# A change to a kernel

A Trainium2 kernel in Tile for eight cores. Each change is traced through the code before it is run; then its result is given, and at the end why.

## The inputs

From the reference program:

~~~python
D_MODEL = 1024
BATCH = 1
SEQ = 2048
DEPTH = 1
N_MEM = 256
GRID_W = 64
HEAD_DIM = 128
D_MIX = 2 * D_MODEL
A_WIDTH = D_MIX // 2
A_HEADS = A_WIDTH // HEAD_DIM
A_KV_HEADS = A_HEADS // 4
A_GROUP = A_HEADS // A_KV_HEADS
A_KV_WIDTH = A_KV_HEADS * HEAD_DIM
Q_BLOCK = 128
ROPE_AXIS_DIM = HEAD_DIM // 2
ROPE_THETA = 10000.0
B_WIDTH = D_MIX // 4
B_HEADS = B_WIDTH // HEAD_DIM
B_QKV_WIDTH = 3 * B_WIDTH
N_DIR = 2
CONV_K = 5
CHUNK = 64
M_WIDTH = D_MIX // 4
M_HEADS = M_WIDTH // HEAD_DIM
IN_WIDTHS = (A_WIDTH, A_KV_WIDTH, A_KV_WIDTH, B_QKV_WIDTH, N_DIR * B_HEADS, N_DIR * B_HEADS, M_WIDTH, D_MIX)
IN_WIDTH = A_WIDTH + 2 * A_KV_WIDTH + B_QKV_WIDTH + 2 * N_DIR * B_HEADS + M_WIDTH + D_MIX
EPS = 1e-6
kernel_name = "hybrid_parallel_axialgqa_gdeltanet_memxattn"
_drawn_inputs = setup_float32
def setup_float32(seed: int = 0) -> dict:
    key = jax.random.key(0)
    ks = jax.random.split(key, 16)
    f32 = jnp.float32
    nrm = lambda k, shp: jax.random.normal(k, shp, f32)
    dt = jnp.exp(jax.random.uniform(ks[8], (DEPTH, N_DIR, B_HEADS), f32, np.log(1e-3), np.log(1e-1)))
    return {
        "x": nrm(ks[0], (BATCH, SEQ, D_MODEL)),
        "mem": nrm(ks[1], (BATCH, N_MEM, D_MODEL)),
        "norm_pre_w": 1.0 + 0.02 * nrm(ks[2], (DEPTH, D_MODEL)),
        "w_in": nrm(ks[3], (DEPTH, D_MODEL, IN_WIDTH)) * D_MODEL ** -0.5,
        "q_norm_w": 1.0 + 0.02 * nrm(ks[4], (DEPTH, HEAD_DIM)),
        "k_norm_w": 1.0 + 0.02 * nrm(ks[5], (DEPTH, HEAD_DIM)),
        "conv_w": nrm(ks[6], (DEPTH, CONV_K, B_QKV_WIDTH)) * CONV_K ** -0.5,
        "a_log": jnp.log(jax.random.uniform(ks[7], (DEPTH, N_DIR, B_HEADS), f32, 1.0, 16.0)),
        "dt_bias": dt + jnp.log(-jnp.expm1(-dt)),
        "delta_norm_w": 1.0 + 0.02 * nrm(ks[9], (DEPTH, HEAD_DIM)),
        "mem_norm_w": 1.0 + 0.02 * nrm(ks[10], (DEPTH, D_MODEL)),
        "w_mem_kv": nrm(ks[11], (DEPTH, D_MODEL, 2 * M_WIDTH)) * D_MODEL ** -0.5,
        "w_out": nrm(ks[12], (DEPTH, D_MIX, D_MODEL)) * D_MIX ** -0.5,
        "norm_post_w": 1.0 + 0.02 * nrm(ks[13], (DEPTH, D_MODEL)),
    }
def setup_float32(seed=0):
    import zlib
    import numpy as np
    out = dict(_drawn_inputs(seed))
    spreads = {}
    factors = {'q_norm_w': 8.0,
     'k_norm_w': 8.0,
     'delta_norm_w': 3.708,
     'mem_norm_w': 8.0,
     'norm_post_w': 3.878}
    for name, (base, spread) in spreads.items():
        noise = np.random.default_rng([zlib.crc32(name.encode()), seed]).standard_normal(out[name].shape)
        drawn = base * np.exp(spread * noise) if base else spread * noise
        out[name] = __import__('jax').numpy.asarray(drawn.astype(out[name].dtype))
    for name, factor in factors.items():
        out[name] = (out[name] * factor).astype(out[name].dtype)
    return out
def setup_inputs():
    return {k: jnp.asarray(v).astype(jnp.bfloat16) for k, v in setup_float32(0).items()}
~~~

## The kernel

This version passes the check below. Parts that the changes do not touch are left out, as marked.

~~~python
import math
import ml_dtypes
import numpy as np
import concourse.bass as bass
from concourse import mybir
BF = mybir.dt.bfloat16
F32 = mybir.dt.float32
U16 = mybir.dt.uint16
ACT = mybir.ActivationFunctionType
ALU = mybir.AluOpType
AX = mybir.AxisListType
PSUM = bass.MemoryType.PSUM
GROUP = [list(range(8))]
S = 2048
D = 1024
TOK = 256
NT = 16
EPS = 1e-6
ALL = ("core_a", "core_b", "hbm")
C_MNEG, C_ID, C_BD, C_M5, C_M5T, C_M6T, C_INC = (128 * i for i in range(7))
C_IST = 896
C_MST = 928
C_ROT = 1088
C_SEL = 1216
C_D = 1232
C_W = 1234
def input_shard_spec():
    return {
        "x": (None, ALL, None),
        "w_mem_kv": (None, None, ALL),
        "a_log": (None, "hbm", ("core_a", "core_b")),
        "dt_bias": (None, "hbm", ("core_a", "core_b")),
    }
def _dir_table():
    tab = np.zeros((2, 128, C_W), np.float32)
    r = np.arange(128)
    for d in range(2):
        t = tab[d]
        row, col = r[:, None], r[None, :]
        before = (row < col) if d == 0 else (row > col)
        upto = before | (row == col)
        t[:, C_MNEG : C_MNEG + 128] = np.where(upto, 0.0, -30000.0)
        t[:, C_ID : C_ID + 128] = np.eye(128)
        t[:, C_BD : C_BD + 128] = (row // 32) == (col // 32)
        after = (row > col) if d == 0 else (row < col)
        def lev(l):
            return after & ((row >> l) != (col >> l)) & ((row >> (l + 1)) == (col >> (l + 1)))
        t[:, C_M5 : C_M5 + 128] = lev(5)
        t[:, C_M5T : C_M5T + 128] = lev(5).T
        t[:, C_M6T : C_M6T + 128] = lev(6).T
        t[:, C_INC : C_INC + 128] = upto
        for p in range(128):
            t[p, C_IST + p % 32] = 1.0
        for l in range(5):
            m = lev(l)[:32, :32]
            t[:, C_MST + 32 * l : C_MST + 32 * (l + 1)] = np.tile(m, (4, 1))
        for i in range(128):
            q = (i % 64) // 32
            if q == 0:
                t[i + 32, C_ROT + i] = -1.0
            else:
                t[i - 32, C_ROT + i] = 1.0
        for p in range(64):
            t[p, C_SEL + p // 4] = 1.0
        t[:, C_D] = d
        t[:, C_D + 1] = 1 - d
    return tab.reshape(256, C_W).astype(ml_dtypes.bfloat16)
def _rope_table():
    inv = 10000.0 ** (-np.arange(0, 64, 2, dtype=np.float64) / 64)
    tok = np.arange(S)
    ang = np.zeros((128, S))
    for d in range(128):
        pos = tok // 64 if d < 64 else tok % 64
        ang[d] = pos * inv[d % 32]
    out = np.zeros((8, 128, 2, TOK), np.float32)
    for c in range(8):
        a = ang[:, c * TOK : (c + 1) * TOK]
        out[c, :, 0] = np.cos(a)
        out[c, :, 1] = np.sin(a)
    return out.reshape(1024, 2 * TOK)
def kernel(tc, ins, outs):
    nc = tc.nc
    out = outs[0]
    pe, ve, sc, gp, sy = nc.tensor, nc.vector, nc.scalar, nc.gpsimd, nc.sync
    lowp = nc.allow_low_precision(reason="bf16 operands, fp32 accumulation")
    lowp.__enter__()
    x, mem, w_in = ins["x"], ins["mem"], ins["w_in"]
    dirt = nc.inline_tensor(_dir_table(), name="dirtab")
    ropet = nc.inline_tensor(_rope_table(), name="ropetab")
    pid_s = sy.partition_id()
    dir_a = sc.partition_id() % 2
    dir_p = pe.partition_id() % 2
    import contextlib
    es = contextlib.ExitStack()
    P = es.enter_context(tc.tile_pool(name="main", bufs=1))
    W = es.enter_context(tc.tile_pool(name="wts", bufs=5))
    T2 = es.enter_context(tc.tile_pool(name="tmp2", bufs=2))
    T1 = es.enter_context(tc.tile_pool(name="tmp1", bufs=1))
    T3 = es.enter_context(tc.tile_pool(name="tmp3", bufs=3))
    PS = es.enter_context(tc.tile_pool(name="ps", bufs=2, space=PSUM))
    pa_open = tc.tile_pool(name="pa", bufs=4, space=PSUM)
    PD = pa_open.__enter__()
    def behind(inst, others):
        for o in others:
            tc.add_manual_dep(
                inst.ins, o.ins.name, mybir.DependencyInfo(mybir.DependencyClass.NoSync, mybir.DependencyReason.DATA), reason="activation table order"
            )
        return inst
    early_ln, silus, late_ln, sends, mids, soft = [], [], [], [], [], []
    def acc(name="s"):
        return PS.tile([128, 1024], F32, name=name, tag="s")
    def after(inst, other):
        tc.add_manual_dep(inst.ins, other.ins.name, mybir.DependencyInfo(mybir.DependencyClass.Sync, mybir.DependencyReason.DATA), reason="load behind exchange")
    def wload(col, tick=None):
        t = W.tile([128, 8, 512], BF, name="w", tag="w")
        ld = sy.dma_start(out=t[:], in_=w_in[0].rearrange("(k p) c -> p k c", p=128)[:, :, col : col + 512])
        if tick is not None:
            after(ld, tick)
        return t
    sc.preload_act_table_set("natural_log_exp_and_others")
    xt = P.tile([128, 2, D], BF, name="xt", tag="xt4")
    for t in range(2):
        sy.dma_start(out=xt[:, t, :], in_=x[0, t * 128 : (t + 1) * 128, :])
    cb = P.tile([128, C_W], BF, name="cb")
    sy.dma_start(out=cb[:], in_=dirt[bass.ds((pid_s % 2) * 128, 128), :])
    vec = P.tile([128, 64], BF, name="vec")
    V_PRE, V_MEM, V_Q, V_K, V_DN, V_AL, V_DT, V_CW = 0, 8, 16, 17, 18, 19, 20, 24
    sc.dma_start(out=vec[:, V_PRE : V_PRE + 8], in_=ins["norm_pre_w"][0].rearrange("(k p) -> p k", p=128))
    wab = P.tile([128, 8, 16], BF, name="wab")
    sc.dma_start(out=wab[:], in_=w_in[0].rearrange("(k p) c -> p k c", p=128)[:, :, 3072:3088])
    wq_b = wload(1536)
    sy.dma_start(out=vec[:, V_MEM : V_MEM + 8], in_=ins["mem_norm_w"][0].rearrange("(k p) -> p k", p=128))
    for nm, c in (("q_norm_w", V_Q), ("k_norm_w", V_K), ("delta_norm_w", V_DN)):
        sy.dma_start(out=vec[:, c : c + 1], in_=ins[nm][0].rearrange("(p o) -> p o", o=1))
    sy.dma_start(out=vec[:, V_AL : V_AL + 1], in_=ins["a_log"][0].to_broadcast([128, 1]))
    sy.dma_start(out=vec[:, V_DT : V_DT + 1], in_=ins["dt_bias"][0].to_broadcast([128, 1]))
    wk_b = wload(2048)
    wv_b = wload(2560)
    cwv = ins["conv_w"][0].rearrange("t (s c) -> s c t", s=3)
    for s in range(3):
        sy.dma_start(
            out=vec[:, V_CW + 5 * s : V_CW + 5 * (s + 1)],
            in_=cwv[s, bass.ds((pid_s // 2) * 128, 128), :],
        )
    w_kv = wload(1024)
    w_z = []
    vf = P.tile([128, 64], F32, name="vf")
    ident = cb[:, C_ID : C_ID + 128]
    ones_bf = P.tile([128, 128], BF, name="ones_bf")
    ve.memset(ones_bf[:], 1.0)
    ones_f = P.tile([128, 128], F32, name="ones_f")
    gp.memset(ones_f[:], 1.0)
    dflag = P.tile([128, 2], F32, name="dflag")
    incf = P.tile([128, 128], F32, name="incf")
    epst = P.tile([128, 1], F32, name="epst")
    gp.memset(epst[:], EPS)
    mhalf = P.tile([128, 1], F32, name="mhalf")
    gp.memset(mhalf[:], -0.5)
    qkvp = P.tile([128, 3, S + 4], BF, name="qkvp", tag="q12")
    ve.memset(qkvp[:, :, 0:2], 0.0)
    ve.memset(qkvp[:, :, S + 2 : S + 4], 0.0)
    with tc.manual_schedule(engines={mybir.EngineType.PE}):
        warm = P.tile([128, 512], BF, name="warm", tag="h4")
        gp.memset(warm[:], 0.0)
        pwarm = acc("pwarm")
        for i in range(14):
            pe.matmul(pwarm[:, 0:512], lhsT=warm[:, 0:128], rhs=warm[:], start=True, stop=True)
        def norm_transpose(src, vcol, name, pool, tag):
            junk = T1.tile([128, D], BF, name="junk", tag="junk")
            ss = P.tile([128, 2], F32, name=name + "ss")
            for t in range(2):
                behind(sc.activation(junk[:], src[:, t, :], ACT.Square, accum_out=ss[:, t : t + 1]), mids[:1])
            rs = P.tile([128, 2], F32, name=name + "rs")
            gp.tensor_scalar(out=rs[:], in0=ss[:], scalar1=1.0 / D, scalar2=EPS, op0=ALU.mult, op1=ALU.add)
            gp.tensor_tensor(out=rs[:], in0=rs[:], in1=mhalf[:].to_broadcast([128, 2]), op=ALU.pow)
            xs = P.tile([128, 2, D], BF, name=name + "xs", tag="xs4")
            for t in range(2):
                ve.tensor_scalar(out=xs[:, t, :], in0=src[:, t, :], scalar1=rs[:, t : t + 1], scalar2=None, op0=ALU.mult)
            ht = P.tile([128, 8, TOK], BF, name=name + "ht", tag="h4" if name == "x" else "mh4")
            for b in range(2):
                tr = pool.tile([128, 4, TOK], BF, name="trx", tag=tag)
                for j in range(4):
                    for t in range(2):
                        k = b * 4 + j
                        pe.transpose(tr[:, j, t * 128 : (t + 1) * 128], xs[:, t, k * 128 : (k + 1) * 128], ident)
                for j in range(4):
                    k = b * 4 + j
                    if b == 0:
                        ve.tensor_scalar(out=ht[:, k, :], in0=tr[:, j, :], scalar1=vf[:, vcol + k : vcol + k + 1], scalar2=None, op0=ALU.mult)
                    else:
                        sc.activation(ht[:, k, :], tr[:, j, :], ACT.Copy, scale=vf[:, vcol + k : vcol + k + 1])
            return ht
        ve.tensor_copy(out=vf[:, 0:8], in_=vec[:, 0:8])
        hT = norm_transpose(xt, V_PRE, "x", PD, "d")
        def proj_T(ps, w, wc, start_col):
            for k in range(8):
                mm = pe.matmul(ps[:, start_col : start_col + TOK], lhsT=w[:, k, wc : wc + 128], rhs=hT[:, k, :], start=(k == 0), stop=(k == 7))
            return mm
        send1 = P.tile([128, 8, 768], BF, name="send1", tag="s12")
        sendab = P.tile([128, 8, 4], F32, name="sendab")
        pab = PD.tile([128, 32], F32, name="pab", tag="d")
        for t in range(2):
            for k in range(8):
                pe.matmul(pab[:, t * 16 : t * 16 + 16], lhsT=hT[:, k, t * 128 : (t + 1) * 128], rhs=wab[:, k, :], start=(k == 0), stop=(k == 7))
        for t in range(2):
            for ab in range(2):
# ... lines 207 to 210 left out
        abr = P.tile([128, 8, 4], F32, name="abr")
        with tc.collective(replica_groups=GROUP, shared_outs=[abr[:]], sems=1) as cc:
            (rsem,) = cc.sems
            i1 = cc.remote_dma_broadcast_einops(abr[:], sendab[:], remote_sem=rsem, rearrange="R p S f -> S p R f")
            cc.wait_inc(rsem, i1, acquire=[abr[:]])
        def exchange(a, b, stream):
            with tc.collective(replica_groups=GROUP, shared_outs=[qkvp[:, a:b]], sems=1, stream=stream) as cc:
                (rsem,) = cc.sems
                i2 = cc.remote_dma_broadcast_einops(
                    qkvp[:, a:b, 2 : S + 2],
                    send1[:, :, a * TOK : b * TOK].rearrange("p S (s f) -> p S s f", s=b - a),
                    remote_sem=rsem,
                    rearrange="R p S s f -> S p s (R f)",
                )
                cc.wait_inc(rsem, i2, acquire=[qkvp[:, a:b]])
        for s, wt in enumerate((wq_b, wk_b, wv_b)):
            if s == 2:
# ... lines 228 to 231 left out
            for hp in range(2):
                dst = send1[:, hp * 4 : hp * 4 + 4, s * TOK : (s + 1) * TOK].rearrange("p (h d) f -> p h d f", d=2)
                src = ps[:, hp * 512 : hp * 512 + 512].rearrange("p (h f) -> p h f", h=2).unsqueeze(2).to_broadcast([128, 2, 2, TOK])
                if hp == 0:
                    sc.copy(dst, src)
                else:
                    sends.append(ve.tensor_copy(out=dst, in_=src))
        behind(ve.tensor_copy(out=vf[:, 8:21], in_=vec[:, 8:21]), sends[:2])
# ... lines 240 to 243 left out
        memt = P.tile([128, 2, D], BF, name="memt", tag="m4")
        after(sy.dma_start(out=memt[:], in_=mem[0].rearrange("(t p) d -> p t d", p=128)), sends[2])
        wm = P.tile([128, 8, 128], BF, name="wm")
        after(sy.dma_start(out=wm[:], in_=ins["w_mem_kv"][0].rearrange("(k p) c -> p k c", p=128)), sends[2])
        rope = P.tile([128, 2, TOK], F32, name="rope", tag="r2")
        after(sy.dma_start(out=rope[:], in_=ropet[bass.ds(pid_s * 128, 128), :].rearrange("p (a b) -> p a b", a=2)), sends[2])
        def rope_consts(vcol, scale, name):
            wv = vf[:, vcol : vcol + 1]
            cs = P.tile([128, TOK], BF, name=name + "c")
            ve.tensor_scalar(out=cs[:], in0=rope[:, 0, :], scalar1=wv, scalar2=scale, op0=ALU.mult, op1=ALU.mult)
            rt = P.tile([128, 128], BF, name=name + "r")
            ve.tensor_scalar(out=rt[:], in0=cb[:, C_ROT : C_ROT + 128], scalar1=wv, scalar2=None, op0=ALU.mult)
            sn = P.tile([128, TOK], BF, name=name + "s")
            ve.tensor_scalar(out=sn[:], in0=rope[:, 1, :], scalar1=scale, scalar2=None, op0=ALU.mult)
            return cs, sn, rt
        rk_c = rope_consts(V_K, 1.0, "rk")
        rq_c = rope_consts(V_Q, 128.0**-0.5, "rq")
        def rope_raw(ps):
            raw = T2.tile([128, 512], BF, name="raw", tag="raw")
            ve.tensor_copy(out=raw[:], in_=ps)
            sq = T2.tile([128, 512], BF, name="sq", tag="sq")
            sc.activation(sq[:], ps, ACT.Square)
            return raw, sq
        def rope_norm(ps, prt, pss, consts, dst, en, early=None):
            cs, sn, rt = consts
            raw, sq = early or rope_raw(ps)
            pe.matmul(prt, lhsT=rt[:], rhs=raw[:], start=True, stop=True)
            pe.matmul(pss, lhsT=ones_bf[:], rhs=sq[:], start=True, stop=True)
            rb = T2.tile([128, 512], F32, name="rsb", tag="rsb")
            if en is ve:
                ve.tensor_scalar(out=rb[:], in0=pss, scalar1=1.0 / 128, scalar2=EPS, op0=ALU.mult, op1=ALU.add)
                ex = None
            else:
                behind(sc.activation(rb[:], pss, ACT.Ln, scale=1.0 / 128, bias=epst[:]), late_ln)
                ex = sc.activation(rb[:], rb[:], ACT.Exp, scale=-0.5)
            t1 = T2.tile([128, 512], F32, name="rt1", tag="rt1")
            v = lambda a: a.rearrange("p (h f) -> p h f", h=2)
            gp.tensor_tensor(out=v(t1[:]), in0=v(raw[:]), in1=cs[:].unsqueeze(1).to_broadcast([128, 2, TOK]), op=ALU.mult)
            t2 = T1.tile([128, 512], F32, name="rt2", tag="junk")
            ve.tensor_tensor(out=v(t2[:]), in0=v(prt), in1=sn[:].unsqueeze(1).to_broadcast([128, 2, TOK]), op=ALU.mult)
            gp.tensor_tensor(out=t1[:], in0=t1[:], in1=t2[:], op=ALU.add)
            if en is ve:
                return t1, rb
            en.tensor_tensor(out=dst, in0=t1[:], in1=rb[:], op=ALU.mult)
            return ex
        send2 = T2.tile([128, 1032], BF, name="send2", tag="pp")
        gp.memset(send2[:, 512:1032], 1.0)
# ... lines 291 to 298 left out
        def keys():
            return rope_norm(pk[:, 0:512], pk[:, 512:1024], pv[:, 512:1024], rk_c, send2[:, 0:512], ve)
        sendm = P.tile([128, 2, 130], BF, name="sendm")
        gp.memset(sendm[:], 1.0)
        abf = abr[:].rearrange("p r (t a) -> p a (r t)", a=2)
        abo = P.tile([128, 2, 16], F32, name="abo")
        abt = P.tile([128, 2, 16], F32, name="abt")
# ... lines 306 to 310 left out
        spx = P.tile([128, 2, 16], F32, name="spx")
        ve.tensor_scalar(out=spx[:, 0, :], in0=abo[:, 0, :], scalar1=vf[:, V_DT : V_DT + 1], scalar2=None, op0=ALU.add)
        ve.tensor_scalar(out=spx[:, 1, :], in0=abo[:, 1, :], scalar1=-1.0, scalar2=None, op0=ALU.mult)
        spa = P.tile([128, 2, 16], F32, name="spa")
# ... lines 315 to 318 left out
        eal = P.tile([128, 1], F32, name="eal")
        early_ln.append(sc.activation(eal[:], vf[:, V_AL : V_AL + 1], ACT.Exp))
        gt = P.tile([128, 16], F32, name="gt")
        ve.tensor_scalar(out=gt[:], in0=spa[:, 0, :], scalar1=eal[:], scalar2=-1.0, op0=ALU.mult, op1=ALU.mult)
        pg = PD.tile([128, 32], F32, name="pg", tag="d")
        pe.matmul(pg[:, 0:16], lhsT=incf[:], rhs=gt[:], start=True, stop=True)
        pe.matmul(pg[:, 16:32], lhsT=ones_f[:], rhs=gt[:], start=True, stop=True)
        gc = P.tile([128, 32], F32, name="gc")
        ve.tensor_copy(out=gc[:], in_=pg[:])
        dg = P.tile([128, 15, 128], BF, name="dg", tag="d4")
# ... lines 329 to 335 left out
        qs = P.tile([128, 3, S], BF, name="qs", tag="s12")
        slot_off = [(dir_a * (15 - 2 * t) + t) * 128 for t in range(NT)]
        def bank(i):
            return PD.tile([128, 2, 2, 128], F32, name="pc", tag="d")
# ... lines 340 to 350 left out
        sqd = P.tile([128, 2, S], BF, name="sqd", tag="e8")
        qk_silus = list(silus)
        qk_silus.append(behind(sc.activation(sqd[:, 1], qs[:, 1], ACT.Square), silus))
        cv = P.tile([128, 1024], F32, name="cv", tag="ge8")
        for a in range(5):
            src = qkvp[:, 2, a : a + 1024]
            wa = vf[:, V_CW + 10 + a : V_CW + 11 + a]
            if a == 0:
                behind(sc.activation(cv[:], src, ACT.Copy, scale=wa), qk_silus[:4])
            else:
                ve.scalar_tensor_tensor(out=cv[:], in0=src, scalar=wa, in1=cv[:], op0=ALU.mult, op1=ALU.add)
        for b in range(2):
# ... lines 363 to 374 left out
        for i in range(4):
            t = W.tile([128, 4, D], BF, name="w", tag="w")
            sy.dma_start(out=t[:], in_=ins["w_out"][0, i * 512 : (i + 1) * 512, :].rearrange("(k p) c -> p k c", p=128))
            w_o.append(t)
        npw = P.tile([128, D], BF, name="npw")
        sy.dma_start(out=npw[:], in_=ins["norm_post_w"][0:1, :].to_broadcast([128, D]))
        pqs = [acc("pq0")]
        for j in range(4):
# ... lines 383 to 388 left out
    kv = P.tile([128, 8, 1032], BF, name="kv")
    with tc.collective(replica_groups=GROUP, shared_outs=[kv[:]], sems=1, stream=1) as cc:
        (rsem,) = cc.sems
        i1 = cc.remote_dma_broadcast_einops(kv[:], send2[:], remote_sem=rsem, repeat="R p f -> S p R f")
        cc.wait_inc(rsem, i1, acquire=[kv[:]])
    pss = PD.tile([128, 32], F32, name="pss2", tag="d")
    ve.tensor_tensor(out=sqd[:, 0], in0=qs[:, 0], in1=qs[:, 0], op=ALU.mult)
# ... lines 396 to 399 left out
    lnr = P.tile([128, 32], F32, name="lnr")
# ... lines 401 to 403 left out
    crr = P.tile([128, 3, 16], F32, name="crr")
# ... lines 405 to 408 left out
    scl = P.tile([128, 5, 16], F32, name="scl")
# ... lines 410 to 413 left out
    sce = P.tile([128, 5, 16], F32, name="sce")
    mids.append(sc.activation(sce[:], scl[:], ACT.Exp))
    kt_s, r2_s, kb_s, dc_s, bv_s = (sce[:, i, :] for i in range(5))
    r2b = P.tile([128, 16], BF, name="r2b")
    ve.tensor_copy(out=r2b[:], in_=r2_s)
    rows = P.tile([128, 3, 16, 4], BF, name="rows")
# ... lines 420 to 423 left out
    prw = PD.tile([64, 3, 128], BF, name="prw", tag="d")
    for i in range(3):
        pe.transpose(prw[:, i, :], rows[:, i].rearrange("p t f -> p (t f)"), ident)
    r12 = P.tile([128, 256], BF, name="r12")
    gp.memset(r12[:], 0.0)
    ve.tensor_copy(out=r12[0:64, :], in_=prw[:, 1:3, :].rearrange("p a b -> p (a b)"))
    ltx = P.tile([128, 16, 128], BF, name="ltx", tag="d4")
    lt0 = P.tile([128, 128], BF, name="lt0")
# ... lines 432 to 442 left out
    E = P.tile([128, 16, 2, 128], BF, name="E", tag="e8")
    GE = P.tile([128, 16, 2, 128], BF, name="GE", tag="ge8")
    for tp in range(8):
        pe_t = PD.tile([128, 2, 2, 128], F32, name="pet", tag="d")
        for j in range(2):
            t = tp * 2 + j
            dst = pe_t[:, j].rearrange("p a b -> p (a b)")
            pe.matmul(dst, lhsT=ltx[:, t, :], rhs=r12[:], start=True, stop=False)
            pe.matmul(pe_t[:, j], lhsT=ident, rhs=mneg2.unsqueeze(1).to_broadcast([128, 2, 128]), start=False, stop=True)
        mids.append(sc.activation(E[:, tp * 2 : tp * 2 + 2], pe_t[:], ACT.Exp))
        pg_t = PD.tile([128, 2, 2, 128], F32, name="pgt", tag="d")
        for j in range(2):
            t = tp * 2 + j
            ts = slice(t * 128, (t + 1) * 128)
            pe.matmul(pg_t[:, j], lhsT=qs[:, 1, ts], rhs=qs[:, 0:2, ts], start=True, stop=True)
        ve.tensor_tensor(out=GE[:, tp * 2 : tp * 2 + 2], in0=pg_t[:], in1=E[:, tp * 2 : tp * 2 + 2], op=ALU.mult)
    pa_open.__exit__(None, None, None)
    qT = P.tile([128, 8, TOK], BF, name="qT")
    pqs.append(acc("pq0"))
    for j in range(4):
        proj_T(pqs[1], w_q[1], j * 128, j * TOK)
    for hb in range(2):
        early = [rope_raw(pqs[hb][:, h * 512 : h * 512 + 512]) for h in range(2)]
        for h in range(2):
            ph = acc("pq1")
            mids.append(
                rope_norm(
                    None, ph[:, 0:512], ph[:, 512:1024], rq_c, qT[:, hb * 4 + h * 2 : hb * 4 + h * 2 + 2, :].rearrange("p h f -> p (h f)"), gp, early[h]
                )
            )
    PO = es.enter_context(tc.tile_pool(name="po", bufs=1, space=PSUM))
    pd_open = tc.tile_pool(name="pd", bufs=2, space=PSUM)
    PD = pd_open.__enter__()
    mss = P.tile([128, 2], F32, name="mss")
    mxs_ = T2.tile([128, 2, D], BF, name="mxs", tag="pp")
    mjk = T1.tile([128, D], BF, name="mjk", tag="junk")
    for t in range(2):
        behind(sc.activation(mjk[:], memt[:, t, :], ACT.Square, accum_out=mss[:, t : t + 1]), mids)
    gp.tensor_scalar(out=mss[:], in0=mss[:], scalar1=1.0 / D, scalar2=EPS, op0=ALU.mult, op1=ALU.add)
    gp.tensor_tensor(out=mss[:], in0=mss[:], in1=mhalf[:].to_broadcast([128, 2]), op=ALU.pow)
    for t in range(2):
        gp.tensor_scalar(out=mxs_[:, t, :], in0=memt[:, t, :], scalar1=mss[:, t : t + 1], scalar2=None, op0=ALU.mult)
    q12 = P.tile([128, 3, 16, 128], BF, name="q12", tag="q12")
    LTbd, qhT, uu = q12[:, 0], q12[:, 1], q12[:, 2]
    kvb = P.tile([128, 2, 16, 128], BF, name="kvb", tag="e8")
    kbt, vbt = kvb[:, 0], kvb[:, 1]
    ktl = P.tile([128, 16, 128], BF, name="ktl", tag="d4")
    for q in range(4):
        ts = slice(q * 4, q * 4 + 4)
        ptr = PD.tile([128, 2, 4, 128], BF, name="ptr", tag="d")
        for j in range(4):
            t = q * 4 + j
            pe.transpose(ptr[:, 0, j, :], qs[:, 1, t * 128 : (t + 1) * 128], ident)
            pe.transpose(ptr[:, 1, j, :], qs[:, 2, bass.ds((dir_p * (15 - 2 * t) + t) * 128, 128)], ident)
        def bc(a):
            return a[:, ts].unsqueeze(2).to_broadcast([128, 4, 128])
        ve.tensor_tensor(out=kbt[:, ts], in0=ptr[:, 0], in1=bc(kb_s), op=ALU.mult)
        ve.tensor_tensor(out=ktl[:, ts], in0=ptr[:, 0], in1=bc(kt_s), op=ALU.mult)
        ve.tensor_tensor(out=vbt[:, ts], in0=ptr[:, 1], in1=bc(bv_s), op=ALU.mult)
    mixT = P.tile([128, 16, TOK], BF, name="mixT")
    pys = [None, None]
    LATE = 20
    mT = T2.tile([128, 8, TOK], BF, name="mT", tag="pp")
    kvm = P.tile([128, 8, 2, 130], BF, name="kvm")
    def memory_norm():
        free.remove("s")
        tr = PS.tile([128, 8, TOK], BF, name="trm", tag="s")
        held["trm"] = "s"
        for k in range(8):
            for t in range(2):
                pe.transpose(tr[:, k, t * 128 : (t + 1) * 128], mxs_[:, t, k * 128 : (k + 1) * 128], ident)
        for k in range(8):
            sc.activation(mT[:, k, :], tr[:, k, :], ACT.Copy, scale=vf[:, V_MEM + k : V_MEM + k + 1])
        give("trm")
    def memory_project():
        pm = slot("pm")
        for t in range(2):
            for k in range(8):
                pe.matmul(pm[:, t * 128 : (t + 1) * 128], lhsT=mT[:, k, t * 128 : (t + 1) * 128], rhs=wm[:, k, :], start=(k == 0), stop=(k == 7))
        sc.copy(sendm[:, :, 0:128], pm[:, 0:256].rearrange("p (a b) -> p a b", a=2))
        give("pm")
        with tc.collective(replica_groups=GROUP, shared_outs=[kvm[:]], sems=1, stream=2) as cc:
            (rsem,) = cc.sems
            i1 = cc.remote_dma_broadcast_einops(
                kvm[:].rearrange("p r a b -> p r (a b)"), sendm[:].rearrange("p a b -> p (a b)"), remote_sem=rsem, repeat="R p f -> S p R f"
            )
            cc.wait_inc(rsem, i1, acquire=[kvm[:]])
    def delta_out():
        obv = P.tile([128, 2, 4, TOK], F32, name="obv", tag="q12")
        ob, orv = obv[:, 0], obv[:, 1]
        r3 = rec3[:].rearrange("p (h d) f -> p h d f", d=2)
        ve.tensor_tensor(out=ob, in0=r3[:, :, 0, :], in1=r3[:, :, 1, :], op=ALU.add)
        yield
        osq = T2.tile([128, 4, TOK], BF, name="osq", tag="fin")
        sc.activation(osq[:], ob, ACT.Square)
        yield
        ps = slot("pob")
        for b in range(2):
            pe.matmul(ps[:, b * 512 : (b + 1) * 512], lhsT=ones_bf[:], rhs=osq[:, 2 * b : 2 * b + 2].rearrange("p h f -> p (h f)"), start=True, stop=True)
        sc.activation(orv.rearrange("p h f -> p (h f)"), ps[:], ACT.Ln, scale=1.0 / 128, bias=epst[:])
        give("pob")
        yield
        sc.activation(orv, orv, ACT.Exp, scale=-0.5)
        yield
        ve.scalar_tensor_tensor(out=ob, in0=ob, scalar=vf[:, V_DN : V_DN + 1], in1=orv, op0=ALU.mult, op1=ALU.mult)
        ve.tensor_tensor(out=mixT[:, 8:12, :], in0=ob, in1=gz[:, 8:12, :], op=ALU.mult)
    def project(qt, blocks):
        if pys[qt] is None:
            py = slot(f"py{qt}")
            pys[qt] = [py[:, 0:512], py[:, 512:1024]]
        for c in range(2):
            for b in blocks:
                pe.matmul(
                    pys[qt][c],
                    lhsT=mixT[:, b, qt * 128 : (qt + 1) * 128],
                    rhs=w_o[b // 4][:, b % 4, c * 512 : (c + 1) * 512],
                    start=(b == 0),
                    stop=(b == (11 if qt == 0 else 7)),
                )
    def emit(qt):
        ss = T2.tile([128, 2], F32, name="oss", tag="oss")
        junk = T1.tile([128, 2, 512], BF, name="ojk", tag="junk")
        for c in range(2):
            sc.activation(junk[:, c], pys[qt][c], ACT.Square, accum_out=ss[:, c : c + 1])
        rs = T2.tile([128, 1], F32, name="ors", tag="ors")
        ve.tensor_tensor(out=rs[:], in0=ss[:, 0:1], in1=ss[:, 1:2], op=ALU.add)
        sc.activation(rs[:], rs[:], ACT.Ln, scale=1.0 / D, bias=epst[:])
        sc.activation(rs[:], rs[:], ACT.Exp, scale=-0.5)
        yo = T2.tile([128, D], F32, name="yo", tag="pp")
        fin = T2.tile([128, D], BF, name="fin", tag="fin")
        for c in range(2):
            cs = slice(c * 512, (c + 1) * 512)
            ve.scalar_tensor_tensor(out=yo[:, cs], in0=pys[qt][c], scalar=rs[:], in1=npw[:, cs], op0=ALU.mult, op1=ALU.mult)
            ve.tensor_tensor(out=fin[:, cs], in0=yo[:, cs], in1=x2[:, qt, cs], op=ALU.add)
            ev = P.tile([128, 8, 512], BF, name=f"ev{qt}{c}", tag="e8" if c == 0 else "ge8")
            with tc.collective(replica_groups=GROUP, shared_outs=[ev[:]], sems=1, stream=1 + c) as cc:
                (rsem,) = cc.sems
                i1 = cc.remote_dma_broadcast_einops(ev[:], fin[:, cs], remote_sem=rsem, repeat="R p f -> S p R f")
                cc.wait_inc(rsem, i1, acquire=[ev[:]])
            sy.dma_start(out=ov[qt, :, :, cs], in_=ev[:])
    free = ["s", "s"]
    held = {}
    def slot(name):
        kind = free.pop(0)
        t = acc(name) if kind == "s" else PX.tile([128, 1024], F32, name=name, tag="x")
        held[name] = kind
        return t
    def give(name):
        free.append(held.pop(name))
    mqT = P.tile([128, 4, TOK], BF, name="mqT", tag="w2")
    mkT = P.tile([128, 4, 256], BF, name="mkT", tag="r2")
    gz = P.tile([128, 16, TOK], BF, name="gz")
    def memory_queries():
        ps = slot("mq")
        for j in range(4):
            proj_T(ps, w_mq, j * 128, j * TOK)
        sc.activation(mqT[:].rearrange("p h f -> p (h f)"), ps[:], ACT.Copy, scale=128.0**-0.5)
        give("mq")
    def memory_keys():
        ps = slot("mk")
        for h in range(4):
            for mt in range(2):
                pe.matmul(ps[:, h * 256 + mt * 128 : h * 256 + (mt + 1) * 128], lhsT=kvm[:, h, mt, 0:128], rhs=ident, start=True, stop=True)
        sc.copy(mkT[:].rearrange("p h f -> p (h f)"), ps[:])
        give("mk")
    def gate(i):
        b, half = i // 2, i % 2
        ps = PO.tile([128, 1024], F32, name=f"z{i}", tag="po")
        for j in range(2):
            proj_T(ps, w_z[b], half * 256 + j * 128, j * TOK)
        sc.copy(gz[:, 2 * i : 2 * i + 2, :].rearrange("p h f -> p (h f)"), ps[:, 0:512])
    def squash():
        for b in (0, 1, 3, 2):
            gb = gz[:, 4 * b : 4 * b + 4, :].rearrange("p h f -> p (h f)")
            sg = T1.tile([128, 1024], F32, name="sg", tag="sg")
            sc.activation(sg[:], gb, ACT.Exp, scale=-1.0)
            yield
            sc.activation(sg[:], sg[:], ACT.Ln, bias=1.0)
            yield
            sc.activation(sg[:], sg[:], ACT.Exp, scale=-1.0)
            gp.tensor_tensor(out=gb, in0=gb, in1=sg[:], op=ALU.mult)
            yield
    groups = [("a", 0, 0), ("a", 0, 1), ("a", 1, 0), ("m", 0, 3), ("m", 1, 3), ("a", 1, 1)]
    peaks = [(n, r) for n, g in enumerate(groups) for r in range(8 if g[0] == "a" else 1)]
    steps = peaks[:19] + [(3, 0)] + peaks[19:22] + [(4, 0)] + peaks[22:24] + peaks[26:]
    peaks = peaks[:25] + peaks[26:30] + [(4, 0)] + peaks[30:]
    mxs = [P.tile([128, 4, 2], F32, name=f"mx{n}") for n in range(6)]
    biases = [None] * 6
    shifts = {}
    SHIFT = (27, 28, 31, 32)
    parts = [None] * len(steps)
    accs = [None] * 6
    heads = [None] * 6
    def maxima(i):
        n, j = peaks[i]
        kind, qt, g = groups[n]
        qsl = slice(qt * 128, (qt + 1) * 128)
        ps = slot(f"mx{i}")
        nm = T2.tile([128, 4], BF, name="nma", tag="nma") if kind == "m" or j == 7 else None
        if kind == "m":
            for h in range(4):
                pe.matmul(ps[:, h * 256 : (h + 1) * 256], lhsT=mqT[:, h, qsl], rhs=mkT[:, h, :], start=True, stop=True)
            ve.tensor_reduce(out=nm[:], in_=ps[:].rearrange("p (h m) -> p h m", h=4), axis=AX.X, op=ALU.max, negate=True)
        else:
            h, c = j // 2, j % 2
            for k in range(2):
                r = 4 * c + 2 * k
                pe.matmul(
                    ps[:, k * 512 : (k + 1) * 512].rearrange("p (r f) -> p r f", r=2),
                    lhsT=qT[:, g * 4 + h, qsl],
                    rhs=kv[:, r : r + 2, g * 256 : (g + 1) * 256],
                    start=True,
                    stop=True,
                )
            ve.tensor_reduce(out=mxs[n][:, h, c : c + 1], in_=ps[:], axis=AX.X, op=ALU.max)
            if nm is not None:
                ve.tensor_reduce(out=nm[:], in_=mxs[n][:], axis=AX.X, op=ALU.max, negate=True)
        give(f"mx{i}")
        if nm is not None:
            biases[n] = P.tile([128, 4, 128], BF, name=f"bia{n}", tag=f"bia{(0, 1, 0, 2, 2, 1)[n]}")
            ve.tensor_tensor(
                out=biases[n][:], in0=ident.unsqueeze(1).to_broadcast([128, 4, 128]), in1=nm[:].unsqueeze(2).to_broadcast([128, 4, 128]), op=ALU.mult
            )
    def spread(n):
        ps = slot(f"sp{n}")
        pe.matmul(ps[:, 0:512].rearrange("p (h f) -> p h f", h=4), lhsT=ones_bf[:], rhs=biases[n][:], start=True, stop=True)
        shifts[n] = P.tile([128, 4, 128], BF, name=f"shf{n}", tag="m4")
        sc.copy(shifts[n][:].rearrange("p h f -> p (h f)"), ps[:, 0:512])
        give(f"sp{n}")
    def weights(i):
        n, r = steps[i]
        kind, qt, g = groups[n]
        qsl = slice(qt * 128, (qt + 1) * 128)
        ps = slot(f"st{i}")
        for t in range(2):
            dst = ps[:, t * 512 : (t + 1) * 512].rearrange("p (h f) -> p h f", h=4)
            if kind == "m":
                for h in range(4):
                    pe.matmul(dst[:, h], lhsT=mkT[:, h, t * 128 : (t + 1) * 128], rhs=mqT[:, h, qsl], start=(h == 0), stop=False)
            else:
                pe.matmul(dst, lhsT=kv[:, r, g * 256 + t * 128 : g * 256 + (t + 1) * 128], rhs=qT[:, g * 4 : g * 4 + 4, qsl], start=True, stop=i in SHIFT)
            if i not in SHIFT:
                pe.matmul(dst, lhsT=ones_bf[:], rhs=biases[n][:], start=False, stop=True)
        if i in SHIFT:
            sv = ps[:].rearrange("p (t f) -> p t f", t=2)
            ve.tensor_tensor(out=sv, in0=sv, in1=shifts[n][:].rearrange("p h f -> p (h f)").unsqueeze(1).to_broadcast([128, 2, 512]), op=ALU.add)
        parts[i] = T3.tile([128, 2, 4, 128], BF, name="pT", tag="pT")
        sc.activation(parts[i][:].rearrange("p t h f -> p (t h f)"), ps[:], ACT.Exp)
        give(f"st{i}")
    def values(i):
        n, r = steps[i]
        kind, qt, g = groups[n]
        last = kind == "m" or r == 7
        if r == 0:
            if kind == "a":
                accs[n] = PO.tile([128, 2, 2, 256], F32, name="po", tag="po")
            else:
                accs[n] = slot(f"po{n}")[:].rearrange("p (a b f) -> p a b f", a=2, b=2)
        for t in range(2):
            for h in range(4):
                v0 = 512 + (t * 2 + g) * 130
                pe.matmul(
                    accs[n][:, h // 2, h % 2, 0:129],
                    lhsT=parts[i][:, t, h, :],
                    rhs=kvm[:, 4 + h, t, 0:129] if kind == "m" else kv[:, r, v0 : v0 + 129],
                    start=(r == 0 and t == 0 and h % 2 == 0),
                    stop=(last and t == 1 and h % 2 == 1),
                )
        if last:
            po = (accs[n][:] if kind == "a" else accs[n]).rearrange("p a b f -> p (a b) f")
            rinv = T2.tile([128, 4], F32, name="rinv", tag="rinv")
            ve.reciprocal(out=rinv[:].unsqueeze(2), in_=po[:, :, 128:129])
            heads[n] = T2.tile([128, 4, 128], BF, name="hd", tag="hd")
# ... lines 716 to 718 left out
    def close(n):
        _, qt, g = groups[n]
        qsl = slice(qt * 128, (qt + 1) * 128)
        pr = slot(f"cl{n}")
        for h in range(4):
            pe.matmul(pr[:, h * 128 : (h + 1) * 128], lhsT=heads[n][:, h, :], rhs=ident, start=True, stop=True)
        ve.tensor_tensor(
            out=mixT[:, g * 4 : g * 4 + 4, qsl], in0=pr[:, 0:512].rearrange("p (h f) -> p h f", h=4), in1=gz[:, g * 4 : g * 4 + 4, qsl], op=ALU.mult
        )
        give(f"cl{n}")
# ... lines 729 to 732 left out
    LEAD = 9
# ... lines 734 to 762 left out
    x3 = P.tile([128, 3, 16, 32], BF, name="x3", tag="xt4")
    Xst, XTs, Yn = x3[:, 0], x3[:, 1], x3[:, 2]
    Xbd = P.tile([128, 16, 128], BF, name="Xbd", tag="m4")
    XTb = P.tile([128, 16, 128], BF, name="XTb", tag="xs4")
# ... lines 767 to 769 left out
    def expand(dst, src, t0, n, engines):
        for b, en in enumerate(engines):
            pb = slice(32 * b, 32 * b + 32)
            (sc.copy if en is sc else ve.tensor_copy)(out=dst[pb, t0 : t0 + n, 32 * b : 32 * b + 32], in_=src[pb, t0 : t0 + n])
    for l in range(5):
        msk = cb[:, C_MST + 32 * l : C_MST + 32 * (l + 1)].bitcast(U16)
        for h in range(2):
# ... lines 777 to 779 left out
            py = PD.tile([128, 8, 32], F32, name="py", tag="d")
# ... lines 781 to 785 left out
            else:
                pz = PD.tile([128, 8, 32], F32, name="pz", tag="d")
# ... lines 788 to 792 left out
            if l == 4:
                expand(Xbd, Xst, t0, 8, (sc, sc, sc, sc))
    with tc.manual_schedule(engines={mybir.EngineType.PE, mybir.EngineType.Activation, mybir.EngineType.DVE}):
        memory_queries()
        for i in range(4):
# ... lines 798 to 808 left out
    Y5 = P.tile([128, 16, 128], BF, name="Y5", tag="mh4")
# ... lines 810 to 812 left out
    def grp():
        return PD.tile([128, 4, 128], F32, name="pgrp", tag="d")
    for lev in (5, 6):
        for q in range(4):
# ... lines 817 to 827 left out
            for j in range(4):
                pe.matmul(pz[:, j, :], lhsT=Y5[:, q * 4 + j, :], rhs=XTb[:, q * 4 + j, :], start=True, stop=True)
            ve.copy_predicated(XTb[:, ts], m5t if lev == 5 else m6t, pz[:])
    wtok = P.tile([128, 16, 128], BF, name="wtok", tag="mh4")
    MT = P.tile([128, 16, 128], BF, name="MT", tag="xt4")
    for q in range(4):
        ts = slice(q * 4, q * 4 + 4)
        pq = PD.tile([128, 4, 128], F32, name="pq", tag="d")
# ... lines 836 to 858 left out
        ve.tensor_tensor(out=qhT[:, ts], in0=qhT[:, ts], in1=pw[:], op=ALU.subtract)
    with tc.manual_schedule(engines={mybir.EngineType.PE, mybir.EngineType.Activation, mybir.EngineType.DVE}):
        for i in range(0, 8):
            step(i)
    send3 = P.tile([128, S], BF, name="send3", tag="e8")
    st_f = [P.tile([128, 128], F32, name=f"stf{i}") for i in range(2)]
    st = P.tile([128, 16, 128], BF, name="st", tag="mh4")
    gp.memset(st_f[0][:], 0.0)
    gp.memset(st[:, 0], 0.0)
    for t in range(NT):
        sf, sfn = st_f[t % 2], st_f[(t + 1) % 2]
        if t < NT - 1:
            p3 = PD.tile([128, 128], F32, name="p3", tag="d")
# ... lines 872 to 884 left out
    rec3 = P.tile([128, 8, TOK], BF, name="rec3", tag="s12")
    with tc.collective(replica_groups=GROUP, shared_outs=[rec3[:]], sems=1) as cc:
        (rsem,) = cc.sems
        i1 = cc.remote_dma_broadcast_einops(rec3[:], send3[:].rearrange("p (S f) -> p S f", S=8), remote_sem=rsem, rearrange="R p S f -> S p R f")
        cc.wait_inc(rsem, i1, acquire=[rec3[:]])
    pd_open.__exit__(None, None, None)
    PX = es.enter_context(tc.tile_pool(name="px", bufs=1, space=PSUM))
    x2 = P.tile([128, 2, D], BF, name="x2", tag="xt4")
    sy.dma_start(out=x2[:], in_=x[0].rearrange("(t p) d -> p t d", p=128))
    ov = out[0].rearrange("(r q p) d -> q p r d", r=8, q=2)
    with tc.manual_schedule(engines={mybir.EngineType.PE, mybir.EngineType.Activation, mybir.EngineType.DVE}):
        for i in range(8, 34):
            step(i)
# ... lines 898 to 906 left out
~~~

## The check

Each version is built for the chip and then run in the instruction-level simulator with its race detector on. The run must end, and the outputs must be finite and agree with the reference within bounds. A version can fail by a data race, a semaphore race, a deadlock, NaN or inf, wrong values, a read of memory that it has not written, or a refusal by the build. The simulator fills memory that was never written with NaN and refuses most reads of bytes that still belong to an earlier tile. Tile gives a tile its slot at its first write; tiles of one tag take their slots in the order in which the code first writes them, while other ready work may be reordered; a deadlock over slots is found when the kernel is built.

## Change 1, to the kernel above

~~~diff
--- before.py
+++ after.py
@@ -3,6 +3,8 @@
 import numpy as np
 import concourse.bass as bass
 from concourse import mybir
+from concourse.libnrt import PhysicalAddress, logical_to_physical_core_id
+from concourse.replica_groups import get_dma_mask_from_physical
 BF = mybir.dt.bfloat16
 F32 = mybir.dt.float32
 U16 = mybir.dt.uint16
@@ -78,6 +80,11 @@
         out[c, :, 0] = np.cos(a)
         out[c, :, 1] = np.sin(a)
     return out.reshape(1024, 2 * TOK)
+def _root(arm):
+    here = arm.logical - arm.logical % 8
+    root = logical_to_physical_core_id(here)
+    masks = [get_dma_mask_from_physical(logical_to_physical_core_id(here + r), root) for r in range(8)]
+    return PhysicalAddress.from_phys(root), masks[arm.logical % 8], sum(bin(m).count("1") for m in masks)
 def kernel(tc, ins, outs):
     nc = tc.nc
     out = outs[0]
@@ -570,16 +577,30 @@
         sc.activation(rs[:], rs[:], ACT.Exp, scale=-0.5)
         yo = T2.tile([128, D], F32, name="yo", tag="pp")
         fin = T2.tile([128, D], BF, name="fin", tag="fin")
+        evs = [P.tile([128, 8, 512], BF, name=f"ev{qt}{c}", tag="e8" if c == 0 else "ge8") for c in range(2)]
         for c in range(2):
             cs = slice(c * 512, (c + 1) * 512)
             ve.scalar_tensor_tensor(out=yo[:, cs], in0=pys[qt][c], scalar=rs[:], in1=npw[:, cs], op0=ALU.mult, op1=ALU.mult)
             ve.tensor_tensor(out=fin[:, cs], in0=yo[:, cs], in1=x2[:, qt, cs], op=ALU.add)
-            ev = P.tile([128, 8, 512], BF, name=f"ev{qt}{c}", tag="e8" if c == 0 else "ge8")
-            with tc.collective(replica_groups=GROUP, shared_outs=[ev[:]], sems=1, stream=1 + c) as cc:
-                (rsem,) = cc.sems
-                i1 = cc.remote_dma_broadcast_einops(ev[:], fin[:, cs], remote_sem=rsem, repeat="R p f -> S p R f")
-                cc.wait_inc(rsem, i1, acquire=[ev[:]])
-            sy.dma_start(out=ov[qt, :, :, cs], in_=ev[:])
+            if qt == 0:
+                with tc.collective(replica_groups=GROUP, shared_outs=[evs[c][:]], sems=1, stream=1 + c) as cc:
+                    (rsem,) = cc.sems
+                    i1 = cc.remote_dma_broadcast_einops(evs[c][:], fin[:, cs], remote_sem=rsem, repeat="R p f -> S p R f")
+                    cc.wait_inc(rsem, i1, acquire=[evs[c][:]])
+                sy.dma_start(out=ov[qt, :, :, cs], in_=evs[c][:])
+        if qt == 1:
+            with tc.collective(replica_groups=GROUP, shared_outs=[e[:] for e in evs], sems=2, stream=1) as cc:
+                for arm in tc.SwitchCoreId([mybir.EngineType.Pool, mybir.EngineType.SP], n=128):
+                    root, mask, total = _root(arm)
+                    r = arm.logical % 8
+                    for c in range(2):
+                        cc.remote_dma(
+                            evs[c][:, r, :], fin[:, c * 512 : (c + 1) * 512], remote_sem=cc.sems[c], pid=root.pnc, routing_id=root.rid, dma_engine_mask=mask
+                        )
+                    if r == 0:
+                        for c in range(2):
+                            cc.wait_inc(cc.sems[c], total, acquire=[evs[c][:]])
+                            sy.dma_start(out=ov[qt, :, :, c * 512 : (c + 1) * 512], in_=evs[c][:])
     free = ["s", "s"]
     held = {}
     def slot(name):
~~~

### Trace

1. Hunks in order.
 - Imports: `PhysicalAddress`, `logical_to_physical_core_id`, `get_dma_mask_from_physical`. No buffer is touched.
 - New `_root(arm)`: returns the address of the group's first core, this core's DMA engine mask towards it, and a total count of mask bits over eight senders.
 - `emit`: the two `ev` tiles (tags `e8`, `ge8`, pool `P`, bufs=1) move out of the `c` loop into `evs`.
 - `emit`, qt 0: the same broadcast, now under `if qt == 0`, with `evs[c]` in place of `ev`.
 - `emit`, qt 1: one collective on stream 1 with two semaphores. Each core sends two halves of `fin` to the root, and only the arm with `r == 0` waits and stores to `ov[1]`.

2. Tile allocation. Are two `ev` tiles asked for before either is written a slot hazard? For qt 0 the requests are ev00 (`e8`) and ev01 (`ge8`); for qt 1, ev10 (`e8`) and ev11 (`ge8`). The tags differ, and a slot is given at the first write, not at the call. ev10 needs the release of ev00, whose last reader is `sy.dma_start(out=ov[qt, :, :, cs], in_=evs[c][:])` in the qt 0 arm. ev11 needs the same of ev01. Both readers are issued in `emit(0)` and depend on nothing in `emit(1)` if it is called later. Each tile is 8 x 512 x 2 = 8192 bytes, as before, so there is no space growth. Before them `send3` held `e8` and `GE` held `ge8`, as in the old text. No cycle follows from the printed lines. The calls of `emit` themselves are among the lines left out.

3. qt 0 by hand. c=0: `yo` and `fin` columns 0 to 511, broadcast on stream 1 into ev00, one semaphore, wait, store. c=1: columns 512 to 1023, stream 2, ev01. The receiver layout `R p f -> S p R f` gives [128, 8, 512], and `ov[0][:, :, cs]` has shape [128, 8, 512]. This is the old code with a renamed tile.

4. qt 1, data written before it is sent. Both trips of the `c` loop write `fin` through `ve.tensor_tensor(out=fin[:, cs], ...)`, after `yo`. The collective comes after the loop in program order. The remote sends read `fin[:, 0:512]` and `fin[:, 512:1024]`, so each byte read has a writer under the same tile name. The read-after-write edge from DVE is one Tile tracks. `fin` (tag `fin`, bufs=2) follows `osq` and the qt 0 `fin`; those have readers that end earlier, so the slot is free in time.

5. qt 1, destinations. Sender r writes `evs[c][:, r, :]`, shape [128, 512], from a [128, 512] source; both are bf16. r=0 fills row 0, r=3 row 3, r=7 row 7. The eight rows are disjoint and cover the tile, so two senders never meet in the same bytes. The old broadcast put rank R at index R too, so the token order `(r q p)` is kept. `evs[c]` lies at one address on each core if the build is the same program for all; the `SwitchCoreId` arms are branches in one program, so the address in the root's SBUF equals the local one.

6. Could a remote write land in the root while ev00 or ev01 is still being stored to DRAM? The tiles are named in `shared_outs=[e[:] for e in evs]`, which is the mechanism that held the old broadcast back until each receiver's buffer was free. The list now holds both, so both slots are covered before any send. The two tiles share one collective, so the first half waits for the second half's slot; this costs time, not order.

7. Semaphore count. Is `total` the value the root's semaphore reaches? The mask restricts the DMA engines used, and `total` sums `bin(m).count("1")` over all eight senders. Semaphore c receives one transfer per sender, eight in all, and each transfer adds one per engine in its mask if an engine posts its own increment. The Trainium skill's DMA page states that each participating engine's last descriptor is a strongly ordered +1 and that only the full count means all data has landed. Example: with 8-bit masks from each sender, 8 x 8 = 64. The root's own send (r=0) uses `masks[0]` and is in the sum, because the sum runs over `range(8)` with r=0 included. How `remote_dma` counts under a mask is builder behaviour; the printed total is consistent with one increment per masked engine.

8. Could one wait be met by other increments? Of this collective's sends, only those with c=0 raise `cc.sems[0]` and only those with c=1 raise `cc.sems[1]`. The wait is for the sum of all senders, so no subset of rows fills it. On the same DMA page two transfers sharing a semaphore spoil intermediate values; here the full sum is awaited, so that case is shut out. On cores 1 to 7 nothing raises the semaphores and nothing waits on them, so no core hangs on a count that never comes.

9. The store. Root: `cc.wait_inc(cc.sems[c], total, acquire=[evs[c][:]])`, then `sy.dma_start(out=ov[qt, :, :, c * 512 : (c + 1) * 512], in_=evs[c][:])`. c=0 stores columns 0 to 511, c=1 columns 512 to 1023, shape [128, 8, 512] each. SP is in the switch's engine list, so the DMA may be issued in the arm, and plain SBUF to DRAM is legal from SP. The acquire names the tile the DMA reads, which orders the read after the arrival.

10. Cores 1 to 7 no longer write `ov[1]`. Does the check read those cores' outputs? The old text let every core store the whole `out`, which suggests either a copy per core or freedom to take any. If every copy is compared, half of it on seven cores is unwritten. No printed line says which copy is compared. The qt 0 path still stores on all cores. This risk stays open and is the largest one.

11. Arms and build. `_root` maps `arm.logical - arm.logical % 8` to the group base, so with n=128 each arm names the root of its own group of eight. For logical 0 to 7 the base is 0; for 13 it is 8 with r=5. `root.pnc` and `root.rid` come from library code the text does not show; names and arguments are used consistently. Crossbar transposes beside remote writes would be a hang case, but the transposes printed near the tail are PE transposes, not DMA ones.

12. Weighing. Data flow, rows, slots and semaphore totals close from the printed lines. The riskiest new access is the root's read of `evs[c]` after eight remote writes, closed by `cc.wait_inc(cc.sems[c], total, acquire=[evs[c][:]])`. What stays open is the output on cores 1 to 7, where unwritten bytes would read as NaN if compared, and the builder's acceptance of a wait in only one arm. The forecast is a pass, with moderate confidence.

Verdict before the run: it passes the check (chance of passing: 62 in 100).

### Result

The version passed the check.

## Why change 1 passed

A near version read memory that it had not written, or went out of bounds:

~~~text
concourse.bass_interp.WorkerFailure: Worker process crashed during simulation: 2 (exit code 1), 3 (exit code 1), 4 (exit code 1), 5 (exit code 1), 6 (exit code 1), 7 (exit code 1), 8 (exit code 1)
Worker 2 raised RuntimeError: Attempt to read data for sbuf tensor ev10_2831 (id: 208) accessed memory that's potentially conflicting with
- ev00_2681 (line 580, id: 194)
(The other workers' errors are in this exception's `raised`, and on stderr.)
~~~

From that version to this one:

~~~diff
--- before.py
+++ after.py
@@ -591,5 +591,5 @@
         if qt == 1:
             with tc.collective(replica_groups=GROUP, shared_outs=[e[:] for e in evs], sems=2, stream=1) as cc:
-                for arm in tc.SwitchCoreId([mybir.EngineType.Pool], n=128):
+                for arm in tc.SwitchCoreId([mybir.EngineType.Pool, mybir.EngineType.SP], n=128):
                     root, mask, total = _root(arm)
                     r = arm.logical % 8
@@ -601,6 +601,5 @@
                         for c in range(2):
                             cc.wait_inc(cc.sems[c], total, acquire=[evs[c][:]])
-            for c in range(2):
-                sy.dma_start(out=ov[qt, :, :, c * 512 : (c + 1) * 512], in_=evs[c][:])
+                            sy.dma_start(out=ov[qt, :, :, c * 512 : (c + 1) * 512], in_=evs[c][:])
     free = ["s", "s"]
     held = {}
~~~

The place most likely to break is the read of `evs[c]` on cores that receive nothing. After the change only the arm with `r == 0` is sent to, so on the other seven cores ev10 and ev11 are never written for qt 1. What keeps this right is that the store stands inside `if r == 0:`, directly after `cc.wait_inc(cc.sems[c], total, acquire=[evs[c][:]])`, with SP added to `SwitchCoreId` so that the SP queue branches too.

The near version had the store after the switch, on every core. Its message says that reading ev10 conflicted with ev00: those bytes still belonged to the earlier tile of tag `e8`. Workers 2 to 8 failed, seven of eight, and worker 1 is not listed; that worker 1 is the root is likely. The rule, that most reads of bytes of an earlier tile are refused, comes from the check, and the message shows that this read is one of them.

On the root, the store reads a buffer in `acquire=`, so inside its arm it waits for that arm's count. All eight senders fill rows 0 to 7, both halves included, and `total` sums the mask bits of the same eight, so the count stands for every row. The pass agrees with that total; the mask's values are not printed.

On a chip. No chip run of this version is shown, and a pass in the simulator leaves that open.

The trace in hindsight. The forecast was right. Step 9 decided it: the store follows the wait in the root's arm. Step 10 came nearest the real hazard, but asked only about unwritten DRAM output, not about a read of `evs` where nothing arrives. Its doubt is settled, and so is the one step 12 adds: the check accepts `ov[1]` stored from the root alone, and the builder accepts a wait in one arm.

Step 8 is false in "nothing waits on them", as its reason for no hang: a dependent after the join waits for the largest count announced over the arms, and the kernel's end waits for every announced count. No core hangs because the join pads the other arms up to that largest count; the pass agrees with this.

Step 2 rested on left-out calls of `emit`. Step 7's one increment per masked engine was a guess, which the pass supports.

To carry over. When a broadcast becomes a gather to one core, and the cores do not write the receive buffer themselves, check that every read of it sits in the receiving core's arm behind its wait, since on the other cores the tile is then never written.
